# A change to a kernel

A Trainium2 kernel in raw Bass. Each change is traced through the code before it is run; then its result is given, and at the end why.

## The inputs

From the reference program:

~~~python
D_MODEL = 1024
BATCH = 1
SEQ = 1024
DEPTH = 1
DEC_BATCH = 8
DEC_SEQ = 4
PAST_LEN = 8192
PAGE_SIZE = 128
D_MIX = D_MODEL
D_ATTN = D_MIX // 2
D_CONV = D_MIX - D_ATTN
HEAD_DIM = 64
N_HEADS = D_ATTN // HEAD_DIM
N_KV_HEADS = 2
GROUP = N_HEADS // N_KV_HEADS
KV_DIM = N_KV_HEADS * HEAD_DIM
WINDOW = 128
ATTN_BLOCK = WINDOW
WIN_BUF = min(WINDOW, PAST_LEN)
CONV_W = 3
IN_SPLITS = (D_ATTN, D_ATTN + KV_DIM, D_ATTN + 2 * KV_DIM,
             D_ATTN + 2 * KV_DIM + D_CONV, D_ATTN + 2 * KV_DIM + 2 * D_CONV)
IN_COLS = D_ATTN + 2 * KV_DIM + 3 * D_CONV
N_ADA = 6
PEER_HEADS = 8
N_KEYS = 128
N_EXPERTS = N_KEYS * N_KEYS
PEER_TOPK = 16
D_KEY = 256
D_HALF = D_KEY // 2
PEER_BLOCK = 256
EPS = 1e-6
NEG_INF = -1e30
kernel_name = 'hymba_conv_swa_peer_step'
_drawn_inputs = setup_inputs
def setup_inputs(seed: int = 0) -> dict:
    key = jax.random.key(seed)
    ks = jax.random.split(key, 20)
    def nrm(k, shape, scale):
        return jax.random.normal(k, shape, jnp.float32) * scale
    return {
        'x_prompt': nrm(ks[0], (BATCH, SEQ, D_MODEL), 1.0),
        'x_sample': nrm(ks[1], (DEC_BATCH, DEC_SEQ, D_MODEL), 1.0),
        'c_prompt': nrm(ks[2], (BATCH, D_MODEL), 1.0),
        'c_sample': nrm(ks[3], (DEC_BATCH, D_MODEL), 1.0),
        'cache_k': nrm(ks[4], (DEPTH, DEC_BATCH, WIN_BUF, N_KV_HEADS, HEAD_DIM), 1.0),
        'cache_v': nrm(ks[5], (DEPTH, DEC_BATCH, WIN_BUF, N_KV_HEADS, HEAD_DIM), 1.0),
        'state_conv': nrm(ks[6], (DEPTH, DEC_BATCH, CONV_W - 1, D_CONV), 1.0),
        'norm_mix_g': 1.0 + nrm(ks[7], (DEPTH, D_MODEL), 0.05),
        'norm_ffn_g': 1.0 + nrm(ks[8], (DEPTH, D_MODEL), 0.05),
        'w_ada': nrm(ks[9], (DEPTH, D_MODEL, N_ADA * D_MODEL), 0.5 * D_MODEL ** -0.5),
        'b_ada': nrm(ks[10], (DEPTH, N_ADA * D_MODEL), 0.01),
        'w_in': nrm(ks[11], (DEPTH, D_MODEL, IN_COLS), D_MODEL ** -0.5),
        'conv_w': nrm(ks[12], (DEPTH, CONV_W, D_CONV), CONV_W ** -0.5),
        'attn_sinks': nrm(ks[13], (DEPTH, N_HEADS), 1.0),
        'w_out': nrm(ks[14], (DEPTH, D_MIX, D_MODEL), D_MIX ** -0.5),
        'peer_wq': nrm(ks[15], (DEPTH, D_MODEL, PEER_HEADS * D_KEY), D_MODEL ** -0.5),
        'peer_keys': nrm(ks[16], (DEPTH, PEER_HEADS, 2, N_KEYS, D_HALF), D_HALF ** -0.5),
        'peer_u': nrm(ks[17], (DEPTH, N_EXPERTS, D_MODEL), D_MODEL ** -0.5),
        'peer_v': nrm(ks[18], (DEPTH, N_EXPERTS, D_MODEL), 1.0),
        'norm_final_g': 1.0 + nrm(ks[19], (D_MODEL,), 0.05),
    }
def setup_inputs(seed=0):
    import zlib
    import numpy as np
    out = dict(_drawn_inputs(seed))
    spreads = {}
    factors = {'attn_sinks': 4.31}
    for name, (base, spread) in spreads.items():
        noise = np.random.default_rng([zlib.crc32(name.encode()), seed]).standard_normal(out[name].shape)
        drawn = base * np.exp(spread * noise) if base else spread * noise
        out[name] = jnp.asarray(drawn.astype(out[name].dtype))
    for name, factor in factors.items():
        out[name] = (out[name] * factor).astype(out[name].dtype)
    return out
~~~

## The kernel

This version passes the check below. Parts that the changes do not touch are left out, as marked.

~~~python
from contextlib import ExitStack
import numpy as np
import concourse.bass as bass
from concourse import mybir
D = 1024
KT = D // 128
SEQ, NS, TS = 1024, 8, 4
NSAMP = NS * TS
T = SEQ + NSAMP
PT = SEQ // 128
TT = PT + 1
AHEAD = 3
DH, NH, NKV = 64, 8, 2
GRP = NH // NKV
# ... lines 15 to 19 left out
PH, NK, TOPK = 8, 128, 16
# ... lines 21 to 42 left out
def rows_of(t):
    return 128 if t < PT else NSAMP
ORDER = [0, 1, 2, 3, 4, 5] + [base + c for c in range(CT) for base in (6, 10, 14)]
LATER = PT - AHEAD
FIRST = 8 * AHEAD
CA = AHEAD * 128
NA = CA + NSAMP
NB = LATER * 128
HALF = ((0, 384), (384, NB))
EARLY = list(range(AHEAD)) + [PT]
# ... lines 53 to 59 stand in the diff
    parts = [("T", AHEAD - 1)] + [("X", t) for t in range(AHEAD, PT)] + [("Q", h) for h in range(PH)] + [("W", q) for q in range(4)]
    parts += [("I", 2 * pos + half) for pos in range(len(ORDER)) for half in range(2)] + [("VN", 1)]
    for blk in range(AHEAD, PT):
        n = 2 * blk
        parts += [("S", n), ("P", n - 1), ("V", blk - 1), ("S", n + 1), ("P", n)] if blk > AHEAD else [
            ("S", n), ("KN", 1), ("S", n + 1), ("UT", 1), ("P", n)]
# ... lines 66 to 73 stand in the diff
def v_slot(m, k):
    r = v_row(m, k)
    return k % RING if r is None else r % VMORE
def v_free(m, k):
    r, batch = v_row(m, k), m * NV + k // VB
    if r is None:
        return max(batch - 1, 0)
# ... lines 81 to 86 stand in the diff
EV = [sum(kind != "H0" for kind, _ in PIECES[:i]) for i in range(len(PIECES) + 1)]
# ... lines 88 to 109 left out
def build(nc, a, out):
    ctx = ExitStack()
    with ctx:
        def sb(name, shape, dt=f32):
            return ctx.enter_context(nc.sbuf_tensor(name, shape, dt))
        def sem(name):
# ... lines 116 to 122 stand in the diff
            n = int(np.prod(shape))
            v = arena[0:p, off:off + n]
            if len(shape) == 2:
                v = v.rearrange("p (a b) -> p a b", a=shape[0])
            if len(shape) == 3:
                v = v.rearrange("p (a b c) -> p a b c", a=shape[0], b=shape[1])
            return v
# ... lines 130 to 142 left out
        modrow, brow, grow = R(27296, 3, 512), R(28832, 3, 512), R(30368, 512)
# ... lines 144 to 154 left out
        S = [R(48288, GRP, 256), R(45216, GRP, 256)]
        PTb = [R(49312 + 1024 * i, 2, 512) for i in range(2)]
# ... lines 157 to 163 stand in the diff
        h2T2 = R(18688, KT, 128)
# ... lines 165 to 170 left out
        acc, vTB = R(49568, NB), R(50208, NB)
# ... lines 172 to 180 stand in the diff
        h2r = R(37024, KT, 128)
        Yp, x2b, g2v, gfv = (R(38048 + D * i, D) for i in range(4))
# ... lines 183 to 185 left out
        h2T = [R(43168 + D * i, KT, 128) for i in range(2)]
# ... lines 187 to 190 left out
        h2TS = sb("h2TS", [128, KT, NSAMP])
        ident, sel = sb("ident", [128, 128]), sb("sel", [128, NSAMP])
# ... lines 193 to 195 left out
        utail = sb("utail", [128, CT, 16])
        q16 = sb("q16", [128, NS, 16])
# ... lines 198 to 204 stand in the diff
        smx, sden = sb("smx", [16, NS]), sb("sden", [16, NS])
        ses = sb("ses", [16, NS])
# ... lines 207 to 223 left out
        sinkS = sb("sinkS", [16, NKV])
        PS = ctx.enter_context(nc.psum_tensor("PS", [128, 8, 512], f32))
# ... lines 226 to 243 stand in the diff
        wq_ld = [sem(f"wq_ld{i}") for i in range(4)]
        sc_ld = [sem(f"sc_ld{i}") for i in range(2)]
        u_ld = [sem(f"u_ld{i}") for i in range(UBUFS)]
        v_ld = [sem(f"v_ld{i}") for i in range(VSEMS)]
        last_ld = [sem(f"last_ld{i}") for i in range(5)]
# ... lines 249 to 252 left out
        def zrow(t):
            return zq[min(t, PT - 1)].rearrange("p a b -> p (a b)")
        def x1_rows(t):
            return x1_d[t * 128:t * 128 + rows_of(t), :]
# ... lines 257 to 271 left out
        def _(sp):
# ... lines 273 to 309 left out
            for kv in range(NKV):
                sp.dma_start(woutA[kv * 64:(kv + 1) * 64, 0:4, :],
                             a["w_out"][kv * 256:(kv + 1) * 256, :].rearrange("(i d) c -> d i c", d=64)).then_inc(s["wout_ld"], 16)
            sp.dma_start(woutA[:, 4:8, :], a["w_out"][512:1024, :].rearrange("(k p) c -> p k c", p=128)).then_inc(s["wout_ld"], 16)
            load_win(12)
            load_win(13)
# ... lines 316 to 323 stand in the diff
                load_win(pos)
            wqv = a["peer_wq"].rearrange("(k p) c -> p k c", p=128)
            sp.wait_ge(s["pe_p2"], len(ORDER))
            for i in range(2):
                sp.dma_start(keysN[i], a["peer_keys"].rearrange("h q n c -> n (h q) c")[:, i * PH:(i + 1) * PH, :]).then_inc(s["keys_ld"], 16)
            sp.wait_ge(s["piece_pe"], len(BESIDE))
            for h in range(3):
                sp.dma_start(wqA[h], wqv[:, :, h * 256:(h + 1) * 256]).then_inc(wqA_ld[h], 16)
            def load_scores(m):
                sp.wait_ge(s["idx_ready"], m - 1)
                if m >= 8:
# ... lines 335 to 352 stand in the diff
            sp.dma_start(sc_d[2:8, :, :].rearrange("m p c -> p m c"), stages).then_inc(s["sc_st"], 16)
            sp.wait_ge(s["sc_st"], 16)
            def load_winB(pos):
                sp.wait_ge(s["piece_pe"], AT[("Q", PH - 3) if pos == 0 else ("Q", PH - 1) if pos < 3 else ("I", 2 * pos - 5)] + 1)
# ... lines 357 to 360 left out
            def load_unit(m):
                load_scores(m)
# ... lines 363 to 370 stand in the diff
            sp.wait_ge(x1_st[0], 16)
# ... lines 372 to 376 left out
            sp.dma_start(g2v, mod_d[0, 5 * D:6 * D].partition_broadcast(128)).then_inc(s["vec6_ld"], 16)
            sp.dma_start(gfv, a["norm_final_g"].partition_broadcast(128)).then_inc(s["vec6_ld"], 16)
# ... lines 379 to 412 stand in the diff
        def _(po):
            po.wait_ge(s["ticked"], 1)
            for j in range(4):
                po.dma_start(brow[32 * j:32 * j + 9, :, :],
                             a["b_ada"].rearrange("(g j c) -> j g c", g=3, j=4)[j].partition_broadcast(9)).then_inc(s["row_ld"], 16)
# ... lines 418 to 479 left out
            def gather_v(m, b):
                if m == 0 and b == 0:
# ... lines 482 to 489 stand in the diff
                    po.indirect_dma_start(
# ... lines 491 to 493 left out
            def gather_last():
                po.wait_ge(s["pe_qn"], (TT - AHEAD) * PH)
# ... lines 496 to 513 left out
        def _(pe):
# ... lines 515 to 536 left out
            def piece(i):
                kind, n = PIECES[i]
                pe.wait_ge(s["piece_ev"], EV[i])
                if kind == "VN":
                    src, count = (vTB, LATER) if n else (vT, AHEAD)
# ... lines 542 to 547 left out
                if kind == "KN" and n == 0:
                    pe.transpose(PS[0:NSAMP, 6, 0:128], vT[:, CA:NA], ident[:, :])
                    pe.transpose(PS[0:NSAMP, 6, 128:256], kT[:, SEQ:T], ident[:, :])
# ... lines 551 to 556 stand in the diff
                        last = pe.transpose(PS[:, 6 + m // 4, (m % 4) * 128:(m % 4 + 1) * 128], cKn[:, m, :], ident[:, :])
                if kind == "S":
                    blk, p = n // 2, n % 2 * 64
                    lo = 128 if blk == 0 else 0
# ... lines 561 to 620 left out
                if kind == "I":
                    pos, half = n // 2, n % 2
                    lo, hi = HALF[half]
# ... lines 624 to 631 left out
                if kind in ("H0", "H1"):
# ... lines 633 to 637 left out
                    for k in range(KT):
# ... lines 639 to 645 stand in the diff
            for i in range(4):
# ... lines 647 to 651 left out
            pe.wait_ge(s["mod_ev"], 1)
# ... lines 653 to 743 left out
            pe.wait_ge(s["qA_ev"], PH)
            def queries(t, h):
                i, r = (t - AHEAD) * PH + h, rows_of(t)
                if i:
# ... lines 748 to 755 stand in the diff
                    for k in range(KT):
                        last = mm(PS[:, 6, half * r:(half + 1) * r], wq[:, k, c * 128:(c + 1) * 128], rhs[:, k, :], start=k == 0, stop=k == KT - 1)
                last.then_inc(s["pe_qn"], 1)
            def scores(m):
                t, c, u = m // 8, m // 2 % 4, m % 2
                pe.wait_ge(s["qn_ev"], (t - AHEAD) * PH + HU * u + HU)
                if m > FIRST:
                    pe.wait_ge(s["sn_ev"], m - FIRST)
                for j in range(HU):
                    h = HU * u + j
                    for half in range(2):
# ... lines 767 to 772 stand in the diff
                if q == 0 and m % 2 == 0 and m >= 2:
# ... lines 774 to 800 left out
            pe.wait_ge(s["h2T_ev"], 2)
            for n in range(UNITS + 2):
                t, h = (n + 9) // 8, (n + 9) % 8
                for q in range(NV):
                    for i in gap(n, q)[:1]:
                        piece(i)
                    if q == 1 and n % 2 == 1 and n >= 3:
# ... lines 808 to 813 stand in the diff
                        scores(n + 2)
                    if q == NV - 1 and n == FIRST - 1 or q == 1 and n >= FIRST and t < TT:
# ... lines 816 to 823 left out
        def _(ac):
# ... lines 825 to 873 left out
            def load_wqA(j):
                h = j % PH
                ac.dma_start(wqA[j % 3], wqv[:, :, h * 256:(h + 1) * 256]).then_inc(wqA_ld[j % 3], 16)
            def x1_load(t):
                ac.dma_start(x1B[t % 2][0:rows_of(t), :], x_rows(t)).then_inc(x4_ld[t % 2], 16)
            def x1_store(t, src):
                ac.dma_start(x1_rows(t), src).then_inc(x1_st[t % 2], 16)
            def exps_of(n):
                ac.wait_ge(s["m_done"], n + 1)
                par, lo = n % 2, 128 if n < 2 else 0
                for h in range(GRP):
# ... lines 885 to 906 stand in the diff
                    ac.wait_ge(s["piece_pe"], i + 1)
                    if kind == "VN":
# ... lines 909 to 911 left out
                    last.then_inc(s["piece_ev"], 1)
                    late_exps(i)
                    ac.wait_ge(s["piece_ev"], EV[i + 1])
                    dst, src = {"VN": (out["v_prompt"], vnat[:, PT - 1, :]), "KN": (out["k_prompt"], kn7), "UT": (out["conv_prompt"], utP)}[kind]
                    ac.dma_start(dst, src).then_inc(s["late_st"], 16)
# ... lines 917 to 921 left out
                        ac.dma_start(wout[:, 4:8, :], a["w_out"][512:1024, :].rearrange("(k p) c -> p k c", p=128)).then_inc(s["woutB_ld"], 16)
# ... lines 923 to 929 stand in the diff
                if kind == "S" and n < 2 * AHEAD:
                    exps_of(n)
# ... lines 932 to 937 stand in the diff
                if kind == "H1":
                    r = rows_of(n)
                    last = act_(zrow(n)[0:r, :], PS[0:r, 6:8, :].rearrange("p b c -> p (b c)"), ACT.Copy)
                if kind == "X":
                    if n == AHEAD:
                        ac.wait_ge(s["pe_h2T"], 2)
# ... lines 944 to 968 left out
                if kind == "I":
                    ct, (lo, hi) = ORDER[n // 2], HALF[n % 2]
                    src = PS[:, 6 + n % 2, 0:hi - lo]
                    if ct in (4, 5) or ct >= 10:
                        dst = kT[:, CA + lo:CA + hi] if ct == 4 else vTB[:, lo:hi] if ct == 5 else cgB[ct % 2][:, lo:hi]
# ... lines 974 to 976 left out
                    else:
                        k = ct if ct < 4 else ct - 2
# ... lines 979 to 1011 stand in the diff
# ... lines 1012 to 1021 left out
            def spread(g):
# ... lines 1023 to 1030 stand in the diff
                ac.wait_ge(s["x1_done"], t + 1)
                square_sum(h2A[1] if t == 1 else zq[t].rearrange("p a b -> p (a b)"), x1A[t], 128, t % 2, s["ss4_done"])
# ... lines 1033 to 1040 stand in the diff
            piece(AT["K", 0])
            piece(AT["K", 1])
            take_h2(0)
            ac.wait_ge(s["h2T_ev"], 1)
            spread(0)
            def exps(m):
                par = m % 2
# ... lines 1048 to 1055 left out
            def take_first_scores(m):
                ac.wait_ge(s["pe_sA"], m + 1)
                dst = scb[m] if m < 2 else stage[m - 2]
# ... lines 1059 to 1069 left out
            def take_queries(t, h):
                i, r = (t - AHEAD) * PH + h, rows_of(t)
                ac.wait_ge(s["pe_qn"], i + 1)
                act_(qT4[t % 2][:, 2 * h:2 * h + 2, 0:r], PS[:, 6, 0:2 * r].rearrange("p (a b) -> p a b", a=2), ACT.Copy).then_inc(s["qn_ev"], 1)
            def take_scores(m):
# ... lines 1075 to 1080 stand in the diff
            def selectors(m):
                par = m % 2
# ... lines 1083 to 1097 left out
            for n in range(UNITS + 2):
# ... lines 1099 to 1120 left out
                    act_(sqw[:, :], epsb[:, :], ACT.Sqrt)
# ... lines 1122 to 1132 stand in the diff
                    take_queries(t, h)
                if n + 1 < UNITS:
                    exps(n + 1)
                if n == UNITS + 1 or (n >= 9 and n % 8 == 1):
                    f = PT if n == UNITS + 1 else (n - 9) // 8
                    ac.wait_ge(s["y_sum"], f + 1)
                    r = rows_of(f)
# ... lines 1140 to 1146 stand in the diff
                ve.drain()
                ve.scalar_tensor_tensor(t, y0, y0, ms, ALU.mult, ALU.mult)
# ... lines 1149 to 1155 stand in the diff
            ve.memset(ss9[:, :], 1.0)
# ... lines 1157 to 1167 left out
            def all_rms(b):
                root, ms, y, t = (rin9[:, i, BATCH[b]] for i in range(4))
# ... lines 1170 to 1234 left out
            def sample_soft2(kv):
# ... lines 1236 to 1242 left out
                ve.tensor_tensor(SS, SS, sden[:, :].unsqueeze(2).to_broadcast([16, NS, 160]), ALU.mult).then_inc(s["sp_done"], 1)
            def residual(t, ps, x1, g1):
                ve.tensor_tensor(ps, ps, g1, ALU.mult)
                if t >= AHEAD:
# ... lines 1247 to 1259 stand in the diff
                if before == "S" and m < 2 * AHEAD:
                    soft2(m)
                if i >= 2 and PIECES[i - 2][0] == "S" and PIECES[i - 2][1] >= 2 * AHEAD:
# ... lines 1263 to 1273 stand in the diff
                if kind == "I" and ORDER[n // 2] < 14:
                    return
                if kind == "S" and n >= 2 * AHEAD or kind == "H1":
                    ve.wait_ge(s["piece_ev"], EV[i + 1])
                else:
                    ve.wait_ge(s["piece_pe"], i + 1)
                if kind == "VN":
                    lo, hi = (AHEAD, PT) if n else (0, AHEAD)
# ... lines 1282 to 1284 left out
                if kind == "I":
# ... lines 1286 to 1291 left out
                    ve.tensor_tensor(uB[:, c, 2 + lo:2 + hi], PS[:, 6 + n % 2, 0:hi - lo], cgB[c % 2][:, lo:hi], ALU.mult).then_inc(s["piece_ev"], 1)
# ... lines 1293 to 1295 left out
                if kind == "KN" and n == 0:
                    ve.tensor_copy(vnat[0:NSAMP, PT, :], PS[0:NSAMP, 6, 0:128])
                    ve.tensor_copy(kn8, PS[0:NSAMP, 6, 128:256])
# ... lines 1299 to 1304 stand in the diff
                    par, kv, lo = n % 2, n % 2, 128 if n < 2 else 0
                    if n == 2 * AHEAD:
                        ve.wait_ge(s["biasB_ld"], 16)
                    bias = biasP[:, kv * GRP:(kv + 1) * GRP, lo:256]
                    if n < 2 * AHEAD:
                        ps = PS[:, 6:8, :].rearrange("p b (i c) -> p (b i) c", i=2)
                        ve.scalar_tensor_tensor(S[par][:, :, lo:256], ps[:, :, lo:256], DH ** -0.5, bias, ALU.mult, ALU.add).then_inc(s["piece_ev"], 1)
# ... lines 1312 to 1337 left out
                    return
# ... lines 1339 to 1349 stand in the diff
                if step in (5, 9):
# ... lines 1351 to 1369 left out
            for c in range(CT):
                ve.tensor_copy(utail[:, c, :].rearrange("p (n t) -> p n t", n=NS), uS[:, c, :, TS:TS + 2])
# ... lines 1372 to 1387 stand in the diff
            hP = PS[:, 4:6, :].rearrange("p b c -> p (b c)")
            cf = cand.rearrange("p a b -> p (a b)")
            def top(m, piece):
                par, sc = m % 2, scb[m % 2]
# ... lines 1392 to 1460 left out
            def gated(f):
# ... lines 1462 to 1472 left out
                ve.sem_inc(s["y_sum"], 1)
# ... lines 1474 to 1480 stand in the diff
            for n in range(UNITS + 2):
                f = PT if n == UNITS + 1 else (n - 9) // 8 if n >= 9 and n % 8 == 1 else None
                after = {2: gap(n, 0), 3: gap(n, 1)[:1], 4: gap(n, 1)[1:], 5: gap(n, 2)[:1], 6: gap(n, 2)[1:], 0: gap(n - 1, 3)}
                if n < UNITS:
                    if n % 2 == 0:
                        ve.wait_ge(s["rep_done"], n // 2 + 1)
                    for b in range(NU):
# ... lines 1488 to 1492 left out
                        if n == 0 and b == 6:
# ... lines 1494 to 1499 stand in the diff
                        normed(f)
# ... lines 1501 to 1522 left out
    return {"ident": np.eye(128, dtype=np.float32), "sel": np.tile(np.eye(NSAMP, dtype=np.float32), (4, 1)),
            "iota": np.tile(np.arange(TOPK, dtype=np.float32), (128, 1)), "alibi_p": alibi_p,
            "alibi_s": alibi_s.reshape(16, NKV, NS * 160)}
# ... lines 1526 to 1551 left out
~~~

## The check

Each version is built for the chip and then run in the instruction-level simulator with its race detector on. The run must end, and the outputs must be finite and agree with the reference within bounds. A version can fail by a data race, a semaphore race, a deadlock, NaN or inf, wrong values, a read of memory that it has not written, or a refusal by the build. The simulator fills memory that was never written with NaN and refuses most reads of bytes that still belong to an earlier tile.

## Change 1, to the kernel above

~~~diff
--- before.py
+++ after.py
@@ -53,7 +53,7 @@
 NORMED = EARLY + list(range(AHEAD, PT))
 BATCH = (slice(0, len(EARLY)), slice(len(EARLY), TT))
 BESIDE = [("VN", 0), ("KN", 0), ("CK", 0), ("S", 0), ("S", 1), ("SA", 0), ("SB", 0), ("P", 0), ("P", 1), ("V", 0), ("S", 2), ("SC", 0),
-          ("S", 3), ("SD", 0), ("P", 2), ("SA", 1), ("SB", 1), ("P", 3), ("V", 1), ("S", 4), ("SC", 1), ("S", 5), ("SD", 1), ("P", 4),
+          ("S", 3), ("M2", 0), ("SD", 0), ("P", 2), ("SA", 1), ("SB", 1), ("P", 3), ("V", 1), ("S", 4), ("SC", 1), ("S", 5), ("SD", 1), ("P", 4),
           ("P", 5), ("V", 2)]
 AFTER = [("UT", 0), ("K", 0), ("K", 1), ("K", 2)]
 def woven():
@@ -66,8 +66,8 @@
     parts += [("P", 2 * PT - 1), ("V", PT - 1)]
     for t in range(AHEAD, TT):
         parts += [("H0", t), ("H1", t)]
-        if t > AHEAD:
-            parts.append(("T", t - 1))
+        if t == AHEAD + 1:
+            parts.append(("T", AHEAD))
     return parts + [("T", TT - 1)]
 def v_row(m, k):
     return m * TOPK + k - FIRST * TOPK if m >= FIRST else None
@@ -81,6 +81,9 @@
     if r < RING:
         return batch - 1
     return FIRST * NV + (r - VMORE) // VB + 1 if r >= VMORE else 0
+def h2_of(t):
+    return t + 1 if t <= AHEAD else AHEAD + 2
+LATE = range(AHEAD + 1, PT)
 WOVEN = woven()
 PIECES = BESIDE + AFTER + WOVEN
 AT = {piece: i for i, piece in enumerate(PIECES)}
@@ -116,7 +119,7 @@
             return ctx.enter_context(nc.semaphore(name))
         mod_d = nc.dram_tensor("mod_d", (1 + NS, NADA * D), f32, kind="Internal").ap()
         x1_d = nc.dram_tensor("x1_d", (T, D), f32, kind="Internal").ap()
-        h2T_d = nc.dram_tensor("h2T_d", (PT, 128, D), f32, kind="Internal").ap()
+        h2T_d = nc.dram_tensor("h2T_d", (128, D), f32, kind="Internal").ap()
         sc_d = nc.dram_tensor("sc_d", (FIRST, 128, 2 * NK), f32, kind="Internal").ap()
         arena = sb("arena", [128, 51360])
         def R(off, *shape, p=128):
@@ -157,7 +160,7 @@
         woutA = R(8192, KT, D)
         keysN = [R(0, PH, 128), R(36000, PH, 128)]
         x1A, h2A = [R(27296 + D * i, D) for i in range(AHEAD)], [R(30368 + D * (i % 2), D) for i in range(AHEAD)]
-        vecA = [R(32416 + D * i, D) for i in range(3)]
+        g1A = R(32416, D)
         keysT, keysE = R(16640, 2 * PH, 128), R(44192, PH, 128)
         wqA = [R(45216 + 2048 * i, KT, 256) for i in range(3)]
         qA0, qA12 = R(40096, 2 * PH, 128), R(19712, 2 * PH, 256)
@@ -172,9 +175,9 @@
         utP = R(50848, DC, p=2)
         uB = R(27296, CT, NB + 2)
         wout = R(27296, KT, D)
-        vecB = [R(45216 + D * i, D) for i in range(3)]
-        vecS = [R(18688 + D * i, D, p=NSAMP) for i in range(3)]
-        x1B, h2B, h2Tst = [R(49312, D), R(25088, D)], R(48288, D), [R(50336, KT, 128), R(26112, KT, 128)]
+        g1B = R(45216, D)
+        g1S = R(18688, D, p=NSAMP)
+        x1B, h2B = [R(49312, D), R(25088, D)], R(48288, D)
         wq = R(18688, KT, PH * 256)
         scb = [R(35488 + 256 * i, 2, NK) for i in range(2)]
         dsel = [R(36000 + 512 * i, TOPK, GT) for i in range(2)]
@@ -198,7 +201,8 @@
         carry = sb("carry", [128, CT, 2])
         cwn = sb("cwn", [3 * CT, 128])
         cT = sb("cT", [128, KT, 9])
-        modT = sb("modT", [128, 2, KT, 9])
+        modT, modT2 = sb("modT", [128, 2, KT, 9]), sb("modT2", [128, 2, KT, 9])
+        rin2 = sb("rin2", [128, TT])
         ss, rinv = sb("ss", [128, 3, 2]), sb("rinv", [128, 2])
         ss9, rin9 = sb("ss9", [128, TT]), sb("rin9", [128, 4, TT])
         mx, negm, esk, rs = (sb(n, [128, 2, 4]) for n in ("mx", "negm", "esk", "rs"))
@@ -226,18 +230,16 @@
         names = """const_ld table_ld row_ld state_ld cache_ld bias_ld biasS_ld mod_st pe_modT hT_sc cexp_done ct_ps ct_done
             pe_mod mod_ev ss9_done h_done pe_hT hT_ev pe_p2 p2_evA p2_evD conv_step conv_done z_convA z_conv
             piece_pe piece_ev m_done e_done p_done sm_done se_done sp_done ticked q16_done utail_done carried convB_done woutB_ld biasB_ld late_st
-            wout_ld vecA_ld x1A_ld vecB_ld vecS_ld keys_ld pe_o x1_done ss4_done h2_done pe_h2T h2T_ev
+            wout_ld g1A_ld x1A_ld g1B_ld g1S_ld keys_ld pe_o x1_done ss4_done h2_done pe_h2T h2T_ev
             pe_qA qA_ev pe_sA sA_ev sc_st vec6_ld x1_ld g2s_ld
             idx_ready exp_done dots_done gelu_done w_ready diag_ready pv_done y_ev y_sum fin_rd fin_ss
-            y_out x1B_done pe_cmb rep_done h2r_ev out_st g1_ld pe_qn qn_ev pe_sn sn_ev""".split()
+            y_out x1B_done root_done h2S_done x1T_ld h2R_done pe_late late_ev h2T_st h2T_ld pe_cmb rep_done h2r_ev out_st g1_ld pe_qn qn_ev pe_sn sn_ev""".split()
         s = {n: sem(n) for n in names}
         wada_ld = [sem(f"wada_ld{i}") for i in range(8)]
         x_ld = [sem(f"x_ld{i}") for i in range(2)]
         win_ld = [sem(f"win_ld{i}") for i in range(4)]
         x4_ld = [sem(f"x4_ld{i}") for i in range(2)]
         x1_st = [sem(f"x1_st{i}") for i in range(2)]
-        h2T_st = [sem(f"h2T_st{i}") for i in range(2)]
-        h2T_ld = [sem(f"h2T_ld{i}") for i in range(2)]
         wqA_ld = [sem(f"wqA_ld{i}") for i in range(3)]
         winB_ld = [sem(f"winB_ld{i}") for i in range(3)]
         sc2_st = [sem(f"sc2_st{i}") for i in range(2)]
@@ -316,8 +318,8 @@
             sp.wait_ge(s["piece_ev"], EV[AT["SB", 0] + 1])
             load_sample_bias(1)
             sp.wait_ge(s["mod_st"], 16 * 8)
-            for i, part in enumerate((2, 4, 3)):
-                sp.dma_start(vecA[i], mod_d[0, part * D:(part + 1) * D].partition_broadcast(128)).then_inc(s["vecA_ld"], 16)
+            sp.dma_start(g1A, mod_d[0, 2 * D:3 * D].partition_broadcast(128)).then_inc(s["g1A_ld"], 16)
+            sp.wait_ge(s["piece_pe"], AT["M2", 0] + 1)
             for t in range(AHEAD):
                 sp.dma_start(x1A[t], x_rows(t)).then_inc(s["x1A_ld"], 16)
             for pos in range(14, len(ORDER)):
@@ -335,18 +337,20 @@
                     q = (m - 8) // 4
                     sp.wait_ge(sc2_st[q % 2], 16 * (q // 2 + 1))
                 sp.dma_start(scb[m % 2], sc_d[m, :, :].rearrange("p (a b) -> p a b", a=2)).then_inc(sc_ld[m % 2], 16)
-            def load_h2T(t):
-                sp.wait_ge(s["h2r_ev"], 4 * (t - 1))
-                sp.wait_ge(h2T_st[t % 2], 16 * (t // 2))
-                sp.dma_start(h2T[t % 2], h2T_d[t, :, :].rearrange("p (k c) -> p k c", k=KT)).then_inc(h2T_ld[t % 2], 16)
+            def load_late(t):
+                sp.wait_ge(x1_st[t % 2], 16 * (t // 2 + 1 if t % 2 == 0 else (t + 1) // 2))
+                sp.dma_start(x2b, x1_rows(t)).then_inc(s["x1T_ld"], 16)
             def load_x1(t):
                 sp.dma_start(x2b[0:rows_of(t), :], x1_rows(t)).then_inc(s["x1_ld"], 16)
             def put_out(f):
                 sp.wait_ge(s["y_out"], f + 1)
                 dst = out["y_prompt"][f * 128:(f + 1) * 128, :] if f < PT else out["y_sample"]
                 sp.dma_start(dst, x2b[0:rows_of(f), :]).then_inc(s["out_st"], 16)
+                sp.wait_ge(s["out_st"], 16 * (f + 1))
+            def load_next(f):
                 if f + 1 < TT:
-                    sp.wait_ge(s["out_st"], 16 * (f + 1))
+                    if f + AHEAD in LATE:
+                        sp.wait_ge(s["pe_late"], 2 * f)
                     sp.wait_ge(x1_st[(f + 1) % 2], 16 * ((f + 1) // 2 + 1))
                     load_x1(f + 1)
             sp.wait_ge(s["sA_ev"], 8)
@@ -363,8 +367,17 @@
                 for pos in (2 * m - 11, 2 * m - 10):
                     if 3 <= pos < len(ORDER):
                         load_winB(pos)
-            for m in range(2, 6):
-                load_scores(m)
+            def load_wqA(n):
+                sp.wait_ge(s["piece_pe"], AT["Q", n] + 1)
+                sp.dma_start(wqA[(PH + n) % 3], wqv[:, :, n * 256:(n + 1) * 256]).then_inc(wqA_ld[(PH + n) % 3], 16)
+            load_scores(2)
+            load_scores(3)
+            for n in range(3):
+                load_wqA(n)
+            load_scores(4)
+            for n in range(3, PH - 3):
+                load_wqA(n)
+            load_scores(5)
             for pos in range(3):
                 load_winB(pos)
             load_unit(6)
@@ -379,34 +392,36 @@
             for m in range(9, 13):
                 load_unit(m)
             sp.wait_ge(s["fin_ss"], 1)
-            load_h2T(2)
+            sp.wait_ge(s["h2r_ev"], 4)
+            sp.wait_ge(s["h2T_st"], 16)
+            sp.dma_start(h2T[0], h2T_d[:, :].rearrange("p (k c) -> p k c", k=KT)).then_inc(s["h2T_ld"], 16)
             put_out(0)
+            load_next(0)
             for m in range(13, 20):
                 load_unit(m)
             put_out(1)
             load_scores(20)
             load_scores(21)
+            load_late(AHEAD + 1)
             load_scores(22)
             sp.wait_ge(s["piece_ev"], EV[len(PIECES)])
-            sp.wait_ge(s["h2_done"], TT)
+            sp.wait_ge(s["h2_done"], h2_of(PT))
             for i in range(2):
                 sp.wait_ge(x1_st[i], 16 * (5 if i == 0 else 4))
-                sp.wait_ge(h2T_st[i], 16 * 3)
             for j in range(4):
                 sp.dma_start(wq[:, :, j * 512:(j + 1) * 512], wqv[:, :, j * 512:(j + 1) * 512]).then_inc(wq_ld[j], 16)
-            load_h2T(3)
             load_scores(FIRST - 1)
+            load_next(1)
             for f in range(2, TT):
-                if f + 2 < PT:
-                    load_h2T(f + 2)
                 put_out(f)
+                if f + AHEAD in LATE:
+                    load_late(f + AHEAD)
+                load_next(f)
                 if f == PT - 2:
                     sp.wait_ge(s["pe_sn"], UNITS - FIRST)
                     for j in range(TS):
                         sp.dma_start(g2s[j:NSAMP:TS, :], mod_d[1:9, 5 * D:6 * D]).then_inc(s["g2s_ld"], 16)
             sp.wait_ge(s["out_st"], 16 * TT)
-            for i in range(2):
-                sp.wait_ge(h2T_ld[i], 16 * 3)
             sp.wait_ge(s["g1_ld"], 16 * NG1)
             sp.wait_ge(s["late_st"], 16 * 3)
         @block.gpsimd
@@ -482,8 +497,7 @@
                     po.wait_ge(s["pe_o"], AHEAD)
                 if m == FIRST and b == 2:
                     po.wait_ge(x1_st[0], 16 * 5)
-                    po.wait_ge(h2T_st[0], 16 * 3)
-                    po.wait_ge(s["h2_done"], TT)
+                    po.wait_ge(s["h2_done"], h2_of(PT))
                 for k in range(b * VB, (b + 1) * VB):
                     if k % 2 == 0 and v_free(m, k):
                         po.wait_ge(s["pv_done"], v_free(m, k + 1))
@@ -551,6 +565,11 @@
                     pe.wait_ge(s["state_ld"], 16)
                     for c in range(CT):
                         last = pe.transpose(PS[:, 7, c * 16:(c + 1) * 16], stn[:, c * 128:(c + 1) * 128], ident[0:16, 0:16])
+                if kind == "M2":
+                    pe.wait_ge(s["mod_ev"], 3)
+                    for g in (1, 2):
+                        for c in range(4):
+                            last = pe.transpose(PS[:, 5 + g, c * 128:(c + 1) * 128], modrow[:, g, c * 128:(c + 1) * 128], ident[:, :])
                 if kind == "CK":
                     pe.wait_ge(s["cache_ld"], 32)
                     for m in range(NS):
@@ -639,7 +658,7 @@
                         last = mm(PS[0:r, 6 + half, :], zq[n][:, k, :], wout[:, k, half * 512:(half + 1) * 512], start=k == 0, stop=k == KT - 1)
                 if kind == "T":
                     r, h2 = rows_of(n), h2B if n >= AHEAD else h2A[n]
-                    pe.wait_ge(s["h2_done"], n + 1)
+                    pe.wait_ge(s["h2_done"], h2_of(n))
                     for k in range(KT):
                         last = pe.transpose(PS[:, 6 + k // 4, (k % 4) * r:(k % 4 + 1) * r], h2[0:r, k * 128:(k + 1) * 128], ident[0:r, 0:r])
                 last.then_inc(s["piece_pe"], 1)
@@ -748,8 +767,12 @@
                     pe.wait_ge(s["qn_ev"], i)
                 if t == AHEAD:
                     pe.wait_ge(wq_ld[h // 2], 16)
-                if h == 0 and t < PT:
-                    pe.wait_ge(h2T_ld[t % 2], 16 * (t // 2))
+                if h == 0 and t == AHEAD:
+                    pe.wait_ge(s["piece_ev"], EV[AT["T", AHEAD] + 1])
+                if h == 0 and t in LATE:
+                    pe.wait_ge(s["late_ev"], 2 * (t - AHEAD))
+                if h == 0 and t == PT:
+                    pe.wait_ge(s["h2S_done"], 1)
                 rhs = h2T[t % 2] if t < PT else h2TS
                 for half in range(2):
                     c = 2 * h + half
@@ -767,6 +790,14 @@
                         last = mm(PS[j * GT:(j + 1) * GT, 7, half * 128:(half + 1) * 128], qT4[t % 2][:, 2 * h + half, c * GT:(c + 1) * GT],
                                   keysT[:, 2 * h + half, :], start=True, stop=True)
                 last.then_inc(s["pe_sn"], 1)
+            def turn_late(t, part):
+                if part == 0:
+                    pe.wait_ge(s["h2R_done"], t - AHEAD)
+                pe.wait_ge(s["late_ev"], 2 * (t - AHEAD - 1) + part)
+                for j in range(4):
+                    k = 4 * part + j
+                    last = pe.transpose(PS[:, 6 + j // 2, (2 + j % 2) * 128:(3 + j % 2) * 128], x2b[:, k * 128:(k + 1) * 128], ident[:, :])
+                last.then_inc(s["pe_late"], 1)
             def weigh(m, q):
                 pe.wait_ge(s["diag_ready"], m + 1)
                 pe.wait_ge(v_ld[(m * NV + q) % VSEMS], 16 * VB * ((m * NV + q) // VSEMS + 1))
@@ -808,6 +839,8 @@
                         combine((n - 3) // 2)
                     for i in gap(n, q)[1:]:
                         piece(i)
+                    if q % 2 == 0 and (n + 10) % 8 == 0 and (n + 10) // 8 in LATE:
+                        turn_late((n + 10) // 8, q // 2)
                     if n in (FIRST - 2, FIRST - 1):
                         queries(AHEAD, HU * (n - FIRST + 2) + q)
                     if q == NV - 1 and FIRST <= n + 2 < UNITS:
@@ -885,22 +918,24 @@
                     act_(S[par][:, h, lo:256], S[par][:, h, lo:256], ACT.Exp, bias=negm[:, par, h:h + 1],
                          accum_out=rs[:, par, h:h + 1])
                 act_(esk[:, par, :], esk[:, par, :], ACT.Exp).then_inc(s["e_done"], 1)
+            def modulated(dst, src, k):
+                return act_(dst, src, ACT.Identity, scale=modT2[:, 1, k, 0:1], bias=modT2[:, 0, k, 0:1])
             def late_exps(i):
                 if i and PIECES[i - 1][0] == "S" and PIECES[i - 1][1] >= 2 * AHEAD:
                     exps_of(PIECES[i - 1][1])
             def late_squares(n):
                 r = rows_of(n)
                 ac.wait_ge(s["x1B_done"], n - AHEAD + 1)
+                ac.wait_ge(s["root_done"], n - 1)
                 square_sum(zrow(n), x1B[n % 2][0:r, :], r, n % 2, s["ss4_done"])
                 x1_store(n, x1B[n % 2][0:r, :])
                 if n > AHEAD and n + 1 < TT:
                     ac.wait_ge(x1_st[(n - 1) % 2], 16 * ((n - 1) // 2 + 1))
-                    ac.wait_ge(s["h2_done"], n)
+                    ac.wait_ge(s["h2_done"], AHEAD + 1)
                     x1_load(n + 1)
                 if n == 4:
-                    for v, part in enumerate((2, 4, 3)):
-                        for j in range(TS):
-                            ac.dma_start(vecS[v][j:NSAMP:TS, :], mod_d[1:9, part * D:(part + 1) * D]).then_inc(s["vecS_ld"], 16)
+                    for j in range(TS):
+                        ac.dma_start(g1S[j:NSAMP:TS, :], mod_d[1:9, 2 * D:3 * D]).then_inc(s["g1S_ld"], 16)
             def piece(i):
                 kind, n = PIECES[i]
                 if kind in ("VN", "KN", "UT") and n:
@@ -923,7 +958,7 @@
                     return
                 if kind == "H0" and n > AHEAD:
                     late_squares(n - 1)
-                if kind in ("VN", "KN", "CK", "UT", "H0", "SA"):
+                if kind in ("VN", "KN", "CK", "UT", "H0", "SA", "M2"):
                     return
                 if kind == "I" and ORDER[n // 2] >= 14:
                     return
@@ -932,6 +967,8 @@
                     return
                 if kind == "SB":
                     return
+                if kind == "T" and n == PT:
+                    late_squares(PT)
                 ac.wait_ge(s["piece_pe"], i + 1)
                 if kind == "S":
                     last = act_(S[n % 2], PS[:, 6:8, :].rearrange("p b (i c) -> p (b i) c", i=2), ACT.Copy, scale=DH ** -0.5)
@@ -979,33 +1016,28 @@
                         last = act_(zall[:, AHEAD + lo // 128:AHEAD + hi // 128, k, :], src.rearrange("p (t c) -> p t c", c=128), ACT.Copy)
                 if kind == "T":
                     r = rows_of(n)
-                    dst = h2T2 if n < AHEAD else h2Tst[n % 2] if n < PT else h2TS
-                    if AHEAD + 2 <= n < PT:
-                        ac.wait_ge(h2T_st[n % 2], 16 * (n // 2 - 1))
-                    act_(dst[:, 0:4, :], PS[:, 6, 0:4 * r].rearrange("p (k r) -> p k r", k=4), ACT.Copy)
-                    last = act_(dst[:, 4:8, :], PS[:, 7, 0:4 * r].rearrange("p (k r) -> p k r", k=4), ACT.Copy)
+                    if n == PT:
+                        act_(h2TS[:, 0:4, :], PS[:, 6, 0:4 * r].rearrange("p (k r) -> p k r", k=4), ACT.Copy)
+                        last = act_(h2TS[:, 4:8, :], PS[:, 7, 0:4 * r].rearrange("p (k r) -> p k r", k=4), ACT.Copy)
+                    else:
+                        for k in range(KT):
+                            last = modulated((h2T2 if n < AHEAD else h2T[n % 2])[:, k, :], PS[:, 6 + k // 4, (k % 4) * 128:(k % 4 + 1) * 128], k)
                 last.then_inc(s["piece_ev"], 1)
                 late_exps(i)
-                if kind == "T" and n == PT - 1:
-                    late_squares(PT)
                 if i and PIECES[i - 1][0] == "SB":
                     ac.wait_ge(s["sm_done"], PIECES[i - 1][1] + 1)
                     act_(SS, SS, ACT.Exp)
                     act_(ses[:, :], ses[:, :], ACT.Exp).then_inc(s["se_done"], 1)
-                if kind == "T" and n < PT:
+                if kind == "T" and n < AHEAD:
                     ac.wait_ge(s["piece_ev"], EV[i + 1])
-                    ac.dma_start(h2T_d[n, :, :].rearrange("p (k c) -> p k c", k=KT), dst).then_inc(h2T_st[n % 2], 16)
-                if kind == "Q":
-                    if n + 3 < PH:
-                        load_wqA(PH + n)
+                    ac.dma_start(h2T_d[:, :].rearrange("p (k c) -> p k c", k=KT), h2T2).then_inc(s["h2T_st"], 16)
                 if kind == "W":
                     ac.wait_ge(s["piece_ev"], EV[i + 1])
                     ac.dma_start(sc_d[8 + 4 * n:12 + 4 * n, :, :].rearrange("m p c -> p m c"), stage2[n % 2]).then_inc(sc2_st[n % 2], 16)
                 if kind == "I" and n == 2 * len(ORDER) - 3:
                     ac.dma_start(biasP, a["alibi_p"]).then_inc(s["biasB_ld"], 16)
                 if kind == "V" and n == PT - 1:
-                    for v, part in enumerate((2, 4, 3)):
-                        ac.dma_start(vecB[v], mod_d[0, part * D:(part + 1) * D].partition_broadcast(128)).then_inc(s["vecB_ld"], 16)
+                    ac.dma_start(g1B, mod_d[0, 2 * D:3 * D].partition_broadcast(128)).then_inc(s["g1B_ld"], 16)
                     x1_load(AHEAD)
                     x1_load(AHEAD + 1)
             for pos in range(len(ORDER)):
@@ -1023,8 +1055,14 @@
                 if g:
                     ac.wait_ge(s["rep_done"], g)
                 t, c = g // 4, g % 4
-                if 2 <= t < PT and c == 0:
-                    ac.wait_ge(h2T_ld[t % 2], 16 * (t // 2))
+                if t == 2 and c == 0:
+                    ac.wait_ge(s["h2T_ld"], 16)
+                if t == AHEAD and c == 0:
+                    ac.wait_ge(s["piece_ev"], EV[AT["T", AHEAD] + 1])
+                if t in LATE and c == 0:
+                    ac.wait_ge(s["late_ev"], 2 * (t - AHEAD))
+                if t == PT:
+                    ac.wait_ge(s["h2S_done"], 1)
                 src = h2T[t % 2][:, :, c * GT:(c + 1) * GT] if t < PT else h2TS[:, :, :]
                 act_(h2r.rearrange("p k (j i) -> p k j i", j=4), src.unsqueeze(2).to_broadcast([128, KT, 4, GT]), ACT.Copy).then_inc(s["h2r_ev"], 1)
             def first_squares(t):
@@ -1033,8 +1071,8 @@
                 x1_store(t, x1A[t])
             def take_h2(t):
                 ac.wait_ge(s["pe_h2T"], t + 1)
-                for half in range(2):
-                    last = act_(h2T[t][:, 4 * half:4 * half + 4, :], PS[:, 2 - 2 * t + half, :].rearrange("p (k r) -> p k r", k=4), ACT.Copy)
+                for k in range(KT):
+                    last = modulated(h2T[t][:, k, :], PS[:, 2 - 2 * t + k // 4, (k % 4) * 128:(k % 4 + 1) * 128], k)
                 last.then_inc(s["h2T_ev"], 1)
             act_(sqw[:, :], epsb[:, :], ACT.Sqrt)
             first_squares(0)
@@ -1075,6 +1113,12 @@
                 ac.wait_ge(s["pe_sn"], m - FIRST + 1)
                 ac.wait_ge(s["idx_ready"], m - 1)
                 act_(scb[m % 2], PS[:, 7, 0:256].rearrange("p (a b) -> p a b", a=2), ACT.Copy).then_inc(s["sn_ev"], 1)
+            def take_late(t, part):
+                ac.wait_ge(s["pe_late"], 2 * (t - AHEAD - 1) + part + 1)
+                for j in range(4):
+                    k = 4 * part + j
+                    last = modulated(h2T[t % 2][:, k, :], PS[:, 6 + j // 2, (2 + j % 2) * 128:(3 + j % 2) * 128], k)
+                last.then_inc(s["late_ev"], 1)
             def gelu(m):
                 ac.wait_ge(s["dots_done"], (m + 1) * NU)
                 act_(gel[:, m % 2, :], act[:, m % 2, :], ACT.Gelu).then_inc(s["gelu_done"], 1)
@@ -1122,11 +1166,16 @@
                 for q in range(NV - 1):
                     for i in gap(n, q):
                         piece(i)
+                late = (n + 10) // 8 if (n + 10) % 8 == 0 and (n + 10) // 8 in LATE else None
+                if late is not None:
+                    take_late(late, 0)
                 if n in (FIRST - 2, FIRST - 1):
                     for h2 in range(HU * (n - FIRST + 2), HU * (n - FIRST + 3)):
                         take_queries(AHEAD, h2)
                 if n >= FIRST and t < TT:
                     take_queries(t, h)
+                if late is not None:
+                    take_late(late, 1)
                 if FIRST <= n + 2 < UNITS:
                     take_scores(n + 2)
                 if n == FIRST - 1:
@@ -1140,7 +1189,7 @@
                     square_sum(fjunk[f] if f < 2 else PS[:, 2:4, :].rearrange("p b c -> p (b c)"), x2b[0:r, :], r, 2, s["fin_ss"])
         @block.vector
         def _(ve):
-            def inv_rms(par, r):
+            def inv_rms(par, r, dst):
                 ms, root, y0, t, y1 = (rin[0:r, i:i + 1] for i in range(5))
                 ve.tensor_scalar(ms, ss[0:r, par, 0:1], 1.0 / D, EPS, ALU.mult, ALU.add)
                 ve.reciprocal(y0, ss[0:r, par, 1:2])
@@ -1149,7 +1198,7 @@
                 ve.drain()
                 ve.tensor_scalar(t, t, -0.5, 1.5, ALU.mult, ALU.add)
                 ve.drain()
-                ve.tensor_tensor(rinv[0:r, 1:2], y0, t, ALU.mult)
+                ve.tensor_tensor(dst, y0, t, ALU.mult)
                 ve.drain()
             ve.memset(tickv[:, :], 0.0)
             ve.memset(epsb[:, :], EPS)
@@ -1247,13 +1296,16 @@
                     ve.wait_ge(x4_ld[t % 2], 16 * ((t - AHEAD) // 2 + 1))
                 ve.drain()
                 return ve.tensor_tensor(x1, x1, ps, ALU.add)
-            def norm2(t, h2, x1, scale, shift):
+            def root(t):
                 r = rows_of(t)
                 ve.wait_ge(s["ss4_done"], t + 1)
-                inv_rms(t % 2, r)
-                ve.scalar_tensor_tensor(h2, x1, rinv[0:r, 1:2], scale, ALU.mult, ALU.mult)
-                ve.drain()
-                ve.tensor_tensor(h2, h2, shift, ALU.add).then_inc(s["h2_done"], 1)
+                inv_rms(t % 2, r, rin2[0:r, t:t + 1])
+                ve.sem_inc(s["root_done"], 1)
+            def scale2(t, h2, x1):
+                ve.tensor_scalar(h2, x1, rin2[0:rows_of(t), t:t + 1], None, ALU.mult).then_inc(s["h2_done"], 1)
+            def scale_late(t):
+                ve.wait_ge(s["x1T_ld"], 16 * (t - AHEAD))
+                ve.tensor_scalar(x2b, x2b, rin2[:, t:t + 1], None, ALU.mult).then_inc(s["h2R_done"], 1)
             def piece(i):
                 kind, n = PIECES[i]
                 before, m = PIECES[i - 1] if i else (None, 0)
@@ -1263,11 +1315,22 @@
                     soft2(PIECES[i - 2][1])
                 if i >= 2 and PIECES[i - 2][0] == "SB":
                     sample_soft2(PIECES[i - 2][1])
-                if kind == "H0" and n > AHEAD or kind == "T" and n == PT - 1:
-                    m = n - 1 if kind == "H0" else PT
-                    r, v = rows_of(m), vecB if m < PT else vecS
-                    ve.wait_ge(s["piece_pe"], i if kind == "H0" else i + 1)
-                    norm2(m, h2B[0:r, :], x1B[m % 2][0:r, :], v[1][0:r, :], v[2][0:r, :])
+                if kind == "H0" and n > AHEAD:
+                    root(n - 1)
+                    if n - 1 == AHEAD:
+                        scale2(AHEAD, h2B, x1B[AHEAD % 2])
+                    return
+                if kind == "T" and n == PT:
+                    root(PT)
+                    ve.wait_ge(s["piece_pe"], AT["T", AHEAD] + 1)
+                    scale2(PT, h2B[0:NSAMP, :], x1B[PT % 2][0:NSAMP, :])
+                    ve.wait_ge(s["piece_ev"], EV[i + 1])
+                    for part, op in ((1, ALU.mult), (0, ALU.add)):
+                        last = ve.tensor_tensor(h2TS.rearrange("p k (n t) -> p k n t", n=NS), h2TS.rearrange("p k (n t) -> p k n t", n=NS),
+                                                modT2[:, part, :, 1:9].unsqueeze(3).to_broadcast([128, KT, NS, TS]), op)
+                        if part:
+                            ve.drain()
+                    last.then_inc(s["h2S_done"], 1)
                     return
                 if kind in ("P", "V", "SC", "SD", "K", "H0", "T", "Q", "W", "X") or kind in ("VN", "KN", "UT") and n:
                     return
@@ -1299,6 +1362,10 @@
                     for c in range(CT):
                         ve.tensor_copy(uS[:, c, :, 0:2], PS[:, 7, c * 16:(c + 1) * 16].rearrange("p (n t) -> p n t", n=NS))
                     last = ve.drain()
+                if kind == "M2":
+                    for g, lo in ((1, 2), (2, 0)):
+                        last = ve.tensor_copy(modT2[:, g - 1, :, :].rearrange("p (b c) n -> p b c n", b=2),
+                                              PS[:, 5 + g, :].rearrange("p (c j n) -> p j c n", c=4, j=4)[:, lo:lo + 2, :, 0:9])
                 if kind == "CK":
                     last = ve.tensor_copy(cKT, PS[:, 6:8, :].rearrange("p b (t c) -> p (b t) c", t=4))
                 if kind == "S":
@@ -1339,11 +1406,11 @@
                 if kind == "UT":
                     last = ve.tensor_copy(utP, PS[0:2, 6, :]) if n else ve.tensor_copy(utS, PS[0:16, 7, :])
                 if kind == "H1":
-                    r, v = rows_of(n), vecB if n < PT else vecS
-                    ve.wait_ge(s["vecB_ld"], 48)
+                    r, g1 = rows_of(n), g1B if n < PT else g1S
+                    ve.wait_ge(s["g1B_ld"], 16)
                     if n == PT:
-                        ve.wait_ge(s["vecS_ld"], 16 * 3 * TS)
-                    residual(n, zrow(n)[0:r, :], x1B[n % 2][0:r, :], v[0][0:r, :]).then_inc(s["x1B_done"], 1)
+                        ve.wait_ge(s["g1S_ld"], 16 * TS)
+                    residual(n, zrow(n)[0:r, :], x1B[n % 2][0:r, :], g1[0:r, :]).then_inc(s["x1B_done"], 1)
                     return
                 last.then_inc(s["piece_ev"], 1)
             for step in range(len(ORDER)):
@@ -1372,16 +1439,17 @@
             ve.tensor_copy(carry[:, :, :], uP[:, :, CA:CA + 2])
             ve.drain().then_inc(s["utail_done"], 1)
             ve.sem_inc(s["carried"], 1)
-            ve.wait_ge(s["vecA_ld"], 48)
+            ve.wait_ge(s["g1A_ld"], 16)
             ve.wait_ge(s["x1A_ld"], 16 * AHEAD)
             def first_residual(t):
                 ve.wait_ge(s["pe_o"], t + 1)
                 bank = 2 - 2 * (t % 2)
-                residual(t, PS[:, bank:bank + 2, :].rearrange("p b c -> p (b c)"), x1A[t], vecA[0]).then_inc(s["x1_done"], 1)
+                residual(t, PS[:, bank:bank + 2, :].rearrange("p b c -> p (b c)"), x1A[t], g1A).then_inc(s["x1_done"], 1)
             def first_norm(t):
                 if t == 2:
                     ve.wait_ge(s["pe_h2T"], 1)
-                norm2(t, h2A[t], x1A[t], vecA[1], vecA[2])
+                root(t)
+                scale2(t, h2A[t], x1A[t])
             piece(AT["UT", 0])
             first_residual(0)
             first_norm(0)
@@ -1474,7 +1542,7 @@
             def normed(f):
                 r = rows_of(f)
                 ve.wait_ge(s["fin_ss"], f + 1)
-                inv_rms(2, r)
+                inv_rms(2, r, rinv[0:r, 1:2])
                 ve.scalar_tensor_tensor(x2b[0:r, :], x2b[0:r, :], rinv[0:r, 1:2], gfv[0:r, :], ALU.mult, ALU.mult).then_inc(s["y_out"], 1)
             for part in range(6):
                 top(0, part)
@@ -1494,6 +1562,8 @@
                             first_norm(1)
                         for i in after.get(b, ()):
                             piece(i)
+                        if b == 6 and (n + 11) % 8 == 0 and (n + 11) // 8 in LATE:
+                            scale_late((n + 11) // 8)
                         if f is not None and b == 5:
                             gated(f)
                     if f is not None:
~~~

### Trace

1. Inventory, in the diff's order.
 - BESIDE gains ("M2", 0) at index 13. woven keeps only ("T", 2), ("T", 3) and ("T", 8).
 - h2_of and LATE = 4..7 are added, and h2T_d shrinks to one tile.
 - g1A, g1B and g1S replace vecA, vecB and vecS; h2Tst goes; modT2 and rin2 are added; semaphores are renamed or added.
 - SP: x1A waits for M2, SP takes the wqA loads of the Q pieces from ACT, and load_late and load_next share x2b.
 - Pool waits `h2_of(PT)`.
 - PE: M2 in banks 6 and 7, new waits in queries, and turn_late into banks 6 and 7.
 - ACT: modulated, late_squares, T into h2T[1], spread waits, take_late.
 - DVE: root, scale2, scale_late, sample modulation, M2 evacuation.

2. Does M2 fetch the right parts? The bias layout `(g j c)` has j=4, c=512, so g=1 holds parts 2 and 3, and g=2 holds parts 4 and 5. Part 3 is g=1, j=2..3 (`lo=2`); part 4 is g=2, j=0..1 (`lo=0`). The output k = 4b+c is column b*512+c*128+p. Index 0 is the shift and index 1 the scale, as the old `vecA[2]` and `vecA[1]` were. ACT uses `scale=modT2[:, 1...]`, `bias=modT2[:, 0...]`. The values match. The three mod_ev increments stand in left-out lines.

3. Can the x1A load destroy modrow? Both start at 27296. SP waits `piece_pe >= AT["M2", 0] + 1`, and that increment rides on the last transpose, so modrow has been read. Window loads 14 onward now follow this wait. Where PE places piece 13 among its steps is left out, so no cycle can be shown.

4. h2_done counts: scale2 runs for t=0,1,2,3 and PT, which makes 5. h2_of gives 1,2,3,4 for t=0..3 and 5 for 8. T 3 waits 4, T 8 waits 5, SP and Pool wait 5. All are reachable, and h2B is not rewritten before `piece_pe >= AT["T", AHEAD] + 1`.

5. ss and x1B reuse. late_squares(3) writes ss slot 1, last read by root(1), and waits root_done 2. For n=8 it waits 7, which covers root(6). Is x1_load(6), issued in late_squares(5), ordered after square_sum(4)? root(4) on DVE waits ss4_done 5 before residual(5) raises x1B_done to 3, and ACT waits for that 3. The store of x1(4) is waited by x1_st[0] = 48. Ordered.

6. The x2b hand-over. load_late(4) follows `out_st >= 32`; x1_st[0] 48 is the third even store (0, 2, 4), and for t=5 x1_st[1] 48 is the third odd store (1, 3, 5). scale_late runs at n=21, 29, 37, 45 with x1T_ld 16, 32, 48, 64. load_next(1) waits pe_late 2, load_next(4) waits 8, and four tiles of two increments give 8. At f=2, put_out follows n=25, then load_late(5), scaled at n=29 and turned at n=30. The final tile f=3 arrives after pe_late 4. These counts agree. load_late(4) stands before load_scores(22) and needs the x1(4) store of piece H0 5; the gap map is left out, so that cycle stays only possible.

7. The h2T[1] readers: T 3 rewrites it on ACT, where spread(4..7) is also issued. Queries of t=3 wait `piece_ev` of T 3, and queries of t=4 wait late_ev 2. h2TS is modulated by scale, drain, shift, then h2S_done, and both of its readers wait for that.

8. turn_late's PSUM target is `PS[:, 6 + j // 2, (2 + j % 2) * 128:...]`, columns 256..511 of banks 6 and 7. Queries write `PS[:, 6, half * r:(half + 1) * r]`, columns 0..255 of bank 6. The bytes are disjoint. Are the engines kept apart by bank? The Trainium skill's PSUM page says that two engines on one bank and quadrant collide even at disjoint columns.

9. Trip n=22, PE order: q=0 turn_late(4, 0), then queries(3, 0); q=1 queries(3, 1); q=2 turn_late(4, 1), then queries(3, 2). queries(3, 0) has i=0, so no qn_ev wait, only wq_ld and T 3's piece_ev. ACT's take_late(4, 0) waits pe_late 1 and reads bank 6, columns 256..511, over all partitions. Nothing in queries(3, 0) waits late_ev 1, so a PE write and an ACT read in bank 6 are unordered.

10. Could the second half be closed by its own wait? turn_late(4, 1) waits `late_ev >= 1`, which only covers take_late(4, 0). queries(3, 1) raised pe_qn to 2, and ACT then reads bank 6 in take_queries(3, 1), after take_late(4, 0) in ACT order. turn_late(4, 1) writes bank 6 with no wait on qn_ev 2; queries(3, 2) has that wait but comes later. Again unordered.

11. Middle trip n=30: PE turns (5, 0) at q=0. The query at q=1 (t=4, h=7, i=15) waits qn_ev 15, raised by the previous take_queries, which ACT issues ahead of take_late(5, 0). That does not cover the late read. At q=2 turn_late(5, 1) waits late_ev 3, not qn_ev 16. The last trip, n=46, repeats this with late_ev 7. Bank 7: scores(n+2) at q=3 waits sn_ev and an old qn_ev, while take_late(t, 1) reads bank 7, columns 256..511. The waits in weigh are on diag_ready, whose producer is left out; none of them names the turn just issued.

12. Weighing: values, counts and the x2b hand-over close. A possible deadlock hangs on left-out placement. The unordered PE writes and ACT reads of bank 6 follow from printed lines on every late tile, separated by columns only. A detector that treats a PSUM bank as the unit should report a data race first, at n=22. If only bytes were compared, the version would probably pass.

Verdict before the run: it fails with a data race (chance of passing: 36 in 100).

### Result

The version failed with a data race.

~~~text
PsumBankConflict: PSUM bank conflict (core 0): Activation READ(PS) and the earlier PE WRITE(PS) both use PSUM bank 6, partitions 0-31, and nothing orders them: the earlier instruction is PE instruction #2533 and engine Activation is only synchronized with PE instructions through #2524.
Prior Instruction I-11023 :  PE Matmult out=[dt.float32@PS_set+3200:[[4096, 128], [1, 128]]] in=[dt.float32@arena_set+44192:[[51360, 128], [1, 128]], dt.float32@arena_set+18816:[[51360, 128], [1, 128]]] start_tensor_calc=True stop_tensor_calc=False tile_size=(128, 128) tile_position=(0, 0) 
Current Instruction I-15575 : ACT Activation wait:S[pe_late]>=1 out=[dt.float32@arena_set+43168:[[51360, 128], [1, 128]]] in=[dt.float32@PS_set+3328:[[4096, 128], [1, 128]], dt.float32@modT2_set:[[144, 128], [1, 1]], dt.float32@modT2_set+72:[[144, 128], [1, 1]], 0] func=ActivationFunctionType.Identity 
~~~

## Trying a fix

Step 9 found this. PE #2533 writes PS offset 3200, bank 6, for `queries(3, 0)`, half 1. Activation reads offset 3328 in `take_late(4, 0)`, ordered only through #2524. Steps 10 and 11 name the same gap for later turns and bank 7. The bank needs strict alternation.

~~~diff
--- before.py
+++ after.py
@@ -772,4 +772,6 @@
                 if h == 0 and t in LATE:
                     pe.wait_ge(s["late_ev"], 2 * (t - AHEAD))
+                if t == AHEAD and h in (2, 3):
+                    pe.wait_ge(s["late_ev"], h - 1)
                 if h == 0 and t == PT:
                     pe.wait_ge(s["h2S_done"], 1)
@@ -785,4 +787,6 @@
                 if m > FIRST:
                     pe.wait_ge(s["sn_ev"], m - FIRST)
+                if m % 8 == 0 and t + 1 in LATE:
+                    pe.wait_ge(s["late_ev"], 2 * (t + 1 - AHEAD))
                 for j in range(HU):
                     h = HU * u + j
@@ -794,4 +798,6 @@
                 if part == 0:
                     pe.wait_ge(s["h2R_done"], t - AHEAD)
+                pe.wait_ge(s["qn_ev"], 2 + part if t == AHEAD + 1 else (t - AHEAD) * PH)
+                pe.wait_ge(s["sn_ev"], 8 * (t - AHEAD - 1))
                 pe.wait_ge(s["late_ev"], 2 * (t - AHEAD - 1) + part)
                 for j in range(4):
@@ -840,6 +846,6 @@
                     for i in gap(n, q)[1:]:
                         piece(i)
-                    if q % 2 == 0 and (n + 10) % 8 == 0 and (n + 10) // 8 in LATE:
-                        turn_late((n + 10) // 8, q // 2)
+                    if q >= 2 and (n + 10) % 8 == 0 and (n + 10) // 8 in LATE:
+                        turn_late((n + 10) // 8, q - 2)
                     if n in (FIRST - 2, FIRST - 1):
                         queries(AHEAD, HU * (n - FIRST + 2) + q)
@@ -1168,12 +1174,13 @@
                         piece(i)
                 late = (n + 10) // 8 if (n + 10) % 8 == 0 and (n + 10) // 8 in LATE else None
-                if late is not None:
-                    take_late(late, 0)
                 if n in (FIRST - 2, FIRST - 1):
                     for h2 in range(HU * (n - FIRST + 2), HU * (n - FIRST + 3)):
+                        if late is not None and h2 >= 2:
+                            take_late(late, h2 - 2)
                         take_queries(AHEAD, h2)
                 if n >= FIRST and t < TT:
                     take_queries(t, h)
-                if late is not None:
+                if late is not None and n >= FIRST:
+                    take_late(late, 0)
                     take_late(late, 1)
                 if FIRST <= n + 2 < UNITS:
~~~

At n=22 both engines now follow queries 0 and 1, turn 0, query 2, turn 1, query 3, with a wait at each hand-over. At n=30, 38 and 46 the turns wait for qn_ev 16, 24, 32 and sn_ev 8, 16, 24, and the next scores wait for late_ev. Turns at q=2 and q=3 place no same-trip wait earlier than the failing version did. A cycle through left-out lines, or a fault in the x2b hand-over not yet reached, could remain. Chance of passing: 75 in 100.

The patched version passed the check.

The run confirms that ordering whole banks removes the reported conflict, and that the feared cycle and x2b fault do not show in the simulator; the patched version was not run on a chip. The patch cures the fault and keeps the on-chip turns. It gives up their starts at q=0 and q=2 and the overlap with query evacuation. The strict alternation named in the try is one way and more than the rule asks: a late read that waits for `pe_qn` as well as `pe_late` would also be ordered with the query's write. The `scores` wait at m=24 repeats what `queries(3, 3)` already ensures. No hunk was tested alone.

## Why change 1 failed

The deciding rule is that two engines on one PSUM bank and quadrant must be ordered even when their columns are disjoint. It comes from the Trainium skill's PSUM page, which says that such an overlap raises `PSUM_COLLISION` and returns wrong data on the chip, so harm is possible whenever the two overlap in time (not run). Before the change, each query after the first waited for `qn_ev`, and each later `scores` for `sn_ev`; the late turns added a second stream of writes and reads in the same banks, and `queries(3, 0)`, which writes right after the first turn, waits neither for `qn_ev` nor for `late_ev`.

The trace in hindsight. The verdict before the run was right. Step 9 decided it and names exactly the reported pair; step 8 supplied the bank rule, and both hold, as does step 10. Step 11 is inexact in places. Its "old qn_ev" of `scores` fits n=30, where the wait is 12; at n=22 it is 4, raised in that same trip, and still does not cover `take_late(4, 1)`. Its `sn_ev` wait also fails to exist at n=22, because `if m > FIRST:` is false for m=24. The waits in `weigh` are on `v_ld` as well as `diag_ready`. Since the producer of `diag_ready` is left out, step 12's "on every late tile" goes further than the printed lines for the trips after n=22; the reported pair does not depend on it. The trace did not pair the turn's bank 7 write with `take_scores`; the `sn_ev` wait that the patched version adds in `turn_late` covers it. Steps 3 and 6 left placement doubts that rested on left-out lines. The patched version keeps those loads and waits, moves the turns to q=2 and q=3, adds waits and reorders the takes on ACT, and its simulator run shows no such deadlock. Its unchanged modulation also settles the values of step 2 there.

To carry over. When new transposes are placed in free columns of PSUM banks that another stream already uses, check that every PE write is ordered, before or after, with every access by another engine to the same bank and quadrant, both when the new work follows the old and when the old follows the new.
